# A change to a kernel

A Trainium2 kernel in raw Bass. Each change is traced through the code before it is run; then its result is given, and at the end why.

## The inputs

From the reference program:

~~~python
D_MODEL = 1024
BATCH = 1
SEQ = 1024
DEPTH = 1
DEC_BATCH = 8
DEC_SEQ = 16
PAST_LEN = 256
CHUNK = 64
QBLK = 128
H_A = 8
DH_A = 64
FOX_W = H_A * DH_A
H_B = 4
DK_B = 128
DV_B = 256
GLA_K = H_B * DK_B
GLA_V = H_B * DV_B
GLA_RANK = 16
GLA_TAU = 16
D_FF = 2816
CONV_W = 3
PLE_DIM = 256
LN_EPS = 1e-5
ALPHA = (2 * DEPTH) ** 0.25
BETA = (8 * DEPTH) ** -0.25
IN_SIZES = (FOX_W, FOX_W, FOX_W, H_A, GLA_K, GLA_K, GLA_V, GLA_V, GLA_RANK, D_MODEL, D_MODEL)
D_IN = FOX_W * 3 + H_A + GLA_K * 2 + GLA_V * 2 + GLA_RANK + D_MODEL * 2
kernel_name = "fox_gla_convffn_deepnorm_stream_step"
_drawn_inputs = setup_inputs
def setup_inputs(seed: int = 0) -> dict:
    key = jax.random.key(seed)
    ks = jax.random.split(key, 32)
    def nrm(k, shape, scale):
        return jax.random.normal(k, shape, jnp.float32) * scale
    D = D_MODEL
    return {
        "x_prompt": nrm(ks[0], (BATCH, SEQ, D), 1.0),
        "x_sample": nrm(ks[1], (DEC_BATCH, DEC_SEQ, D), 1.0),
        "cache_fox_k": nrm(ks[2], (DEPTH, DEC_BATCH, PAST_LEN, H_A, DH_A), 1.0),
        "cache_fox_v": nrm(ks[3], (DEPTH, DEC_BATCH, PAST_LEN, H_A, DH_A), 1.0),
        "cache_fox_logf": jax.nn.log_sigmoid(nrm(ks[4], (DEPTH, DEC_BATCH, PAST_LEN, H_A), 1.0) + 3.0),
        "state_gla": nrm(ks[5], (DEPTH, DEC_BATCH, H_B, DK_B, DV_B), 0.1),
        "cache_ffn_conv": nrm(ks[6], (DEPTH, DEC_BATCH, CONV_W - 1, 2 * D_FF), 1.0),
        "p_prompt": nrm(ks[7], (DEPTH, BATCH, SEQ, PLE_DIM), 1.0),
        "p_sample": nrm(ks[8], (DEPTH, DEC_BATCH, DEC_SEQ, PLE_DIM), 1.0),
        "w_in": nrm(ks[9], (DEPTH, D, D_IN), D ** -0.5),
        "b_fgate": jax.random.uniform(ks[10], (DEPTH, H_A), jnp.float32, 1.0, 4.0),
        "w_a2": nrm(ks[11], (DEPTH, GLA_RANK, GLA_K), GLA_RANK ** -0.5),
        "b_a2": nrm(ks[12], (DEPTH, GLA_K), 0.1),
        "g_gla": 1.0 + nrm(ks[13], (DEPTH, GLA_V), 0.05),
        "w_a_out": nrm(ks[14], (DEPTH, FOX_W, D), FOX_W ** -0.5),
        "w_b_out": nrm(ks[15], (DEPTH, GLA_V, D), GLA_V ** -0.5),
        "w_o": nrm(ks[16], (DEPTH, D, D), D ** -0.5 * BETA),
        "ln1_g": 1.0 + nrm(ks[17], (DEPTH, D), 0.05),
        "ln1_b": nrm(ks[18], (DEPTH, D), 0.02),
        "w_up": nrm(ks[19], (DEPTH, D, 2 * D_FF), D ** -0.5),
        "conv_w": nrm(ks[20], (DEPTH, CONV_W, 2 * D_FF), CONV_W ** -0.5),
        "conv_b": nrm(ks[21], (DEPTH, 2 * D_FF), 0.02),
        "w_down": nrm(ks[22], (DEPTH, D_FF, D), D_FF ** -0.5 * BETA),
        "ln2_g": 1.0 + nrm(ks[23], (DEPTH, D), 0.05),
        "ln2_b": nrm(ks[24], (DEPTH, D), 0.02),
        "w_pl": nrm(ks[25], (DEPTH, PLE_DIM, D), PLE_DIM ** -0.5 * BETA),
        "w_plg": nrm(ks[26], (DEPTH, D, D), D ** -0.5),
        "ln3_g": 1.0 + nrm(ks[27], (DEPTH, D), 0.05),
        "ln3_b": nrm(ks[28], (DEPTH, D), 0.02),
    }
def setup_inputs(seed=0):
    import zlib
    import numpy as np
    out = dict(_drawn_inputs(seed))
    spreads = {}
    factors = {'cache_fox_logf': 6.366,
     'state_gla': 3.613,
     'g_gla': 6.581,
     'ln1_b': 2.852,
     'conv_b': 6.448,
     'ln2_b': 2.945,
     'ln3_b': 2.741}
    for name, (base, spread) in spreads.items():
        noise = np.random.default_rng([zlib.crc32(name.encode()), seed]).standard_normal(out[name].shape)
        drawn = base * np.exp(spread * noise) if base else spread * noise
        out[name] = __import__('jax').numpy.asarray(drawn.astype(out[name].dtype))
    for name, factor in factors.items():
        out[name] = (out[name] * factor).astype(out[name].dtype)
    return out
~~~

## The kernel

This version passes the check below. Parts that the changes do not touch are left out, as marked.

~~~python
from contextlib import ExitStack
import numpy as np
import concourse.bass as bass
from concourse import mybir
F32 = mybir.dt.float32
F32R = mybir.dt.float32r
U32 = mybir.dt.uint32
ALU = mybir.AluOpType
ACT = mybir.ActivationFunctionType
AX = mybir.AxisListType
P = 128
D = 1024
KT = D // P
SEQ, DEC_B, DEC_T = 1024, 8, 16
PAST = 256
T = SEQ + DEC_B * DEC_T
NP = SEQ // P
NT = T // P
THIRD = T // 3
H_A, DH = 8, 64
H_B, DK, DV = 4, 128, 256
# ... lines 22 to 31 left out
W_SLOTS = 4
# ... lines 33 to 67 left out
def build(nc, x_prompt, x_sample, cache_fox_k, cache_fox_v, cache_fox_logf, state_gla, cache_ffn_conv,
# ... lines 69 to 72 left out
    with ctx:
# ... lines 74 to 90 left out
        off = {}
# ... lines 92 to 98 left out
        e = place(e, ("R1", 9216), ("R2", 9216), ("R3", 9216), ("R4", 9216))
        off["R5"] = e
        place(off["R1"], ("xh", 9216), ("xl", 9216))
# ... lines 102 to 114 left out
        place(off["R1"], ("qq0", SEQ), ("kk0", SEQ), ("qc0", SEQ), ("qq1", SEQ), ("kk1", SEQ), ("qc1", SEQ),
# ... lines 116 to 129 left out
        e = place(off["R3"], ("qb", 1152), ("kb", 1152), ("zb", 1152), ("b", 1152), ("X", 2 * 1152),
                  ("ks", 1152), ("AT", 1152), ("vb", 2304), ("St", 768), ("S0", 2048), ("ktok", 1024),
                  ("ksm", 1024), ("qsm", 1152), ("on", 768), ("scan", 1152), ("a1T", 1152), ("wa2", 512),
                  ("sq", 256), ("obT", 2304))
        off["qs"] = off["zb"]
        assert e <= M_ALL, e
# ... lines 136 to 142 stand in the diff
        off["woh0"] = off["ringh"]
        place(off["R2"], ("wol1", 4096), ("woh1", 4096), ("b1", 1024))
        off["x1h"], off["x1l"] = off["mh"], off["ml"]
        place(off["R2"], ("hh", 2304), ("hl", 2304), ("wdr", 2048), ("wdh", 2048))
# ... lines 147 to 157 left out
        def named(name, base, *dims, kind=F32):
            t = nc.alloc_sbuf_tensor_at(name, [P, int(np.prod(dims))], kind, offset=SB_BASE + 4 * base)
            v = t[:, :]
            if len(dims) == 2:
                v = v.rearrange("p (a b) -> p a b", a=dims[0])
            if len(dims) == 3:
                v = v.rearrange("p (a b c) -> p a b c", a=dims[0], b=dims[1])
            return v
        def rounded(name, base, *dims):
            return named(name, base, *dims, kind=F32R)
# ... lines 168 to 179 left out
        xh, xl = rounded("x_hi", off["xh"], 3, KT, THIRD), rounded("x_lo", off["xl"], 3, KT, THIRD)
        def x_tile(x, n):
            return x[:, n // 3, :, n % 3 * P:(n % 3 + 1) * P]
        ring, ringh, ringl = (v.rearrange("p s (k c) -> p s k c", k=KT) for v in (
            named("ring_raw", off["ring"], W_SLOTS, KT * P), rounded("ring_hi", off["ringh"], W_SLOTS, KT * P),
            rounded("ring_lo", off["ring"], W_SLOTS, KT * P)))
# ... lines 186 to 197 left out
        TURN_X2 = [6, 7, 8, 3, 4, 5, 0, 1, 2]
# ... lines 199 to 207 left out
        vfr, vfh, vfl = (k(n, off[o], KT, W_VF) for k, n, o in ((named, "vf_raw", "vfr"), (rounded, "vf_hi", "vfh"), (rounded, "vf_lo", "vfr")))
# ... lines 209 to 212 left out
        negC, negCr = negCs[64:64 + H_A, 0:SEQ], rounded("negC_r", off["negCs"], 2176)
        negCh, negCl = negCr[64:64 + H_A, SEQ:2 * SEQ], negCr[96:96 + H_A, 0:SEQ]
        qhi, khi = rounded("q_hi", off["qhi"], SEQ), rounded("k_hi", off["khi"], SEQ)
        qlo, klo = ([rounded(f"{n}_lo{j}", off[f"{n}T"] + j * T, SEQ) for j in range(4)] for n in "qk")
        sets = [[rounded(f"{n}{i}", off[f"{n}{i}"], SEQ) for n in ("qq", "kk", "qc", "kc")] for i in range(3)]
        E = [named(f"e{i}", off[f"e{i}"], 1024) for i in range(3)]
        PL = [rounded(f"p_lo{i}", off[f"e{i}"], 1024) for i in range(3)]
        PH = [rounded(f"p_hi{i}", off[f"ph{i}"], 1024) for i in range(3)]
        VH = [rounded(f"v_hi{i}", off["vset"] + 1040 * i, NP, DH + 1) for i in range(2)]
        VL = [rounded(f"v_lo{i}", off["vset"] + 1040 * i + 520, NP, DH + 1) for i in range(2)]
        idr, causr = rounded("identity_r", off["idr"], P), rounded("causal_r", off["causr"], P)
# ... lines 224 to 226 left out
        mparts, mhl = at(off["mparts"], 2, NP), rounded("m_hi_lo", off["mhl"], NP, 2)
# ... lines 228 to 234 left out
        qb, kb, zb, b16, qs = (at(off[n], T) for n in ("qb", "kb", "zb", "b", "qs"))
# ... lines 236 to 242 left out
        on = at(off["on"], 3, DV)
        a1T = at(off["a1T"], T)[32:32 + RANK]
        a1s = at(off["negCs"], T)[32:32 + RANK]
# ... lines 246 to 254 stand in the diff
        woh = [rounded(f"wo_hi{c}", off[f"woh{c}"], KT, 512) for c in range(2)]
        wol = [rounded(f"wo_lo{c}", off[f"wol{c}"], KT, 512) for c in range(2)]
        x1 = at(off["x1"], NT, D)
        x1h, x1l = rounded("x1_hi", off["x1h"], KT, T), rounded("x1_lo", off["x1l"], KT, T)
# ... lines 259 to 262 left out
        ob_out = nc.dram_tensor("branch_b", (P, H_B, 2, T), F32).ap()
        rawu = named("up_raw", off["ring"], 2, 2, KT * P).rearrange("p e v (k c) -> p e v k c", k=KT)
        wuh = rounded("up_hi", off["ringh"], 2, 2, KT * P).rearrange("p e v (k c) -> p e v k c", k=KT)
        wul = rounded("up_lo", off["ring"], 2, 2, KT * P).rearrange("p e v (k c) -> p e v k c", k=KT)
        rawd = named("down_raw", off["wdr"], 2, D)
        wdh, wdl = rounded("down_hi", off["wdh"], 2, D), rounded("down_lo", off["wdr"], 2, D)
        hh, hl = rounded("h_hi", off["hh"], 2, T), rounded("h_lo", off["hl"], 2, T)
# ... lines 270 to 272 left out
        plgh, plgl = rounded("plg_hi", off["plgh"], KT, D), rounded("plg_lo", off["plgr"], KT, D)
        plh, pll = rounded("pl_hi", off["plh"], 2, D), rounded("pl_lo", off["plr"], 2, D)
# ... lines 275 to 277 left out
        pTh, pTl = rounded("p_hi", off["pTh"], 3, 2, P), rounded("p_lo", off["pTl"], 3, 2, P)
        x2h = [rounded(f"x2_hi{i}", off[o], KT, P) for i, o in enumerate(("wdr", "hh"))]
        x2l = [rounded(f"x2_lo{i}", off[o], KT, P) for i, o in enumerate(("wdh", "hl"))]
# ... lines 281 to 284 left out
        def take(pe, key):
            n = len(turn)
            turn[key] = n
# ... lines 288 to 290 left out
        def filled(key):
            return full[turn[key] % 4]
        def drained(key):
            return free[turn[key] % 4]
        def count(key):
            return turn[key] // 4 + 1
        def product(eng, key):
            eng.wait_ge(filled(key), count(key))
            return ps[:, turn[key] % 4, :]
        def copied(eng, *keys):
            last = {}
            for k in keys:
                last[turn[k] % 4] = max(last.get(turn[k] % 4, 0), count(k))
            for s, v in last.items():
                eng.wait_ge(free[s], v)
        def past_pe(eng, *keys):
            last = {}
            for k in keys:
                last[turn[k] % 4] = max(last.get(turn[k] % 4, 0), count(k))
            for s, v in last.items():
                eng.wait_ge(full[s], v)
# ... lines 312 to 333 left out
        def w_cols(w, c0, kt=KT):
# ... lines 335 to 348 left out
        GATES = [("ga", 0), ("ga", 1), ("gb", 0), ("gb", 1)] + [(n, j) for j in range(2, KT) for n in ("ga", "gb")]
# ... lines 350 to 359 left out
        w_index = {c[0]: n for n, c in enumerate(chunks)}
# ... lines 361 to 390 left out
        s_obi = sem("branch_b_in")
        s_oh = sem("branch_hi_ready")
        s_ol2 = sem("branch_lo_ready")
# ... lines 394 to 502 left out
        def _(pe):
# ... lines 504 to 508 left out
            def split_chain(out, w, x, kt=KT):
                pairs = []
                for k in range(kt):
                    pairs += split3(w[0][:, k, :], w[1][:, k, :], x[0](k), x[1](k))
                return chain(out, pairs)
            def thirds(key, chunk, x, kt=KT, lhs=None, first=None, only=range(3)):
# ... lines 515 to 521 stand in the diff
                if chunk is not None:
                    w_last[chunk] = (*key, only[-1])
            def pair_tile(o, chunk, n):
                s0 = w_index[chunk] % W_SLOTS
# ... lines 526 to 529 left out
            def turn_x(key, n, x):
                o = take(pe, (key, n))
                for k in range(KT):
                    m = tr(o[:, k * P:(k + 1) * P], x[:, k * P:(k + 1) * P], ident)
                m.then_inc(filled((key, n)), 1)
            def third_of(a):
                return lambda k, g: a[:, k, g * THIRD:(g + 1) * THIRD]
            x_parts = [lambda k, g, a=a: a[:, g, k, :] for a in (xh, xl)]
# ... lines 538 to 541 left out
            def qa(j, g):
                thirds(("qa", j), ("qa", j), x_parts, only=(g,))
# ... lines 544 to 589 left out
            def turn_k(n):
# ... lines 591 to 595 left out
                m.then_inc(filled(("kt", n)), 1)
# ... lines 597 to 685 left out
            def turn_again(n):
                pe.wait_ge(s_xt[n], 32)
                turn_x("xT2", n, xs2[n])
# ... lines 689 to 721 left out
            pe.wait_ge(s_ex, NT_S)
            pe.wait_ge(s_oe, 2 * H_A)
            pe.wait_ge(s_cols, 48)
            past_keys(0)
# ... lines 726 to 731 stand in the diff
                    turn_again(TURN_X2[b])
                if b < DEC_B:
                    sample_scores(b)
                if 1 <= b <= DEC_B:
                    sample_turn(b - 1)
                if b in QB_EARLY:
                    g = QB_EARLY[b]
                    copied(pe, *[("xT2", n) for n in range(3 * g, 3 * g + 3)])
                    thirds(("qb", 0), ("qb", 0), x_parts, only=(g,))
                if 2 <= b <= DEC_B + 1:
# ... lines 742 to 754 stand in the diff
                       start=True, stop=True).then_inc(filled(("la", h, g)), 1)
                thirds(("rb", h, 0), ("rb", h, 0), x_parts)
                thirds(("rb", h, 1), ("rb", h, 1), x_parts)
# ... lines 758 to 764 left out
                def level(l):
# ... lines 766 to 768 left out
                    else:
                        a, c = kb, qb
                    o = take(pe, ("lv", h, l, 0))
                    for n in range(NP):
                        t = slice(n * P, (n + 1) * P)
# ... lines 774 to 786 left out
                def fill(n):
                    for name, i, g in fillers(h, n):
                        thirds((name, i), (name, i), x_parts, only=(g,))
# ... lines 790 to 799 left out
                for n in range(NP):
                    o = take(pe, ("u", h, n))
                    mm(o[:, 0:DV], ktok[:, n, :], vb[:, n, :], start=True, stop=True).then_inc(filled(("u", h, n)), 1)
                    t = slice(n * P, (n + 1) * P)
# ... lines 804 to 819 left out
                for c in range(4):
                    o = take(pe, ("us", h, c))
                    for b in range(2):
                        m = mm(o[:, b * DV:(b + 1) * DV], ksm[:, 2 * c + b, :], vb[:, NP, :], start=True, stop=True)
# ... lines 824 to 836 stand in the diff
                for k in range(KT):
                    m = tr(o[:, k * P:(k + 1) * P], x1[:, n, k * P:(k + 1) * P], ident)
                m.then_inc(filled(("x1T", n)), 1)
            for c, n in WO_ORDER:
                if c == 0 and n % 3 == 0:
                    pe.wait_ge(s_mt, 3 * (KT - 1) + n // 3 + 1)
                t = slice(n * P, (n + 1) * P)
# ... lines 844 to 853 left out
            def up(j, d, v, g):
# ... lines 855 to 860 left out
                t = slice(g * THIRD, (g + 1) * THIRD)
# ... lines 862 to 866 left out
                chain(bank[:, b, 0:THIRD], pairs).then_inc(up_full[b], 1)
# ... lines 868 to 874 left out
            def down(j, d, half_tiles):
# ... lines 876 to 878 left out
                for w in half_tiles:
                    b, n = dn_use(j, d, w)
                    t, c = slice(w // 2 * P, (w // 2 + 1) * P), slice(w % 2 * 512, (w % 2 + 1) * 512)
# ... lines 882 to 999 left out
        def _(act):
# ... lines 1001 to 1005 left out
            def copy(out, in_, scale=1.0):
                return act.activation(out, in_, ACT.Copy, scale=scale)
            def split_hi(*names):
                for n in names:
                    if n < FIRST_UP:
                        if n >= W_SLOTS:
                            past_pe(act, w_last[chunks[n - W_SLOTS][0]])
                        act.wait_ge(w_in_sem[n % W_SLOTS], 16 * (n // W_SLOTS + 1))
                        if n in (8, 9):
                            act.wait_ge(w_in_sem[1], 16 * 3)
                            act.wait_ge(s_small, 16 * 3)
                            k = slice(4 * (n - 8), 4 * (n - 7))
                            copy(vfh[:, k, :], vfr[:, k, :]).then_inc(s_rh, 1)
                            continue
                        kt = chunks[n][2]
                        copy(ringh[:, n % W_SLOTS, 0:kt], ring[:, n % W_SLOTS, 0:kt]).then_inc(s_rh, 1)
# ... lines 1022 to 1025 left out
            def qa(j, g):
                o = product(act, ("qa", j, g))
                copy(qT[:, j, g * THIRD:(g + 1) * THIRD], o[:, 0:THIRD], DH ** -0.5).then_inc(drained(("qa", j, g)), 1)
# ... lines 1029 to 1163 left out
            def qb_third(h, g):
                o = product(act, ("qb", h, g))
                copy(qb[:, g * THIRD:(g + 1) * THIRD], o[:, 0:THIRD], DK ** -0.5).then_inc(drained(("qb", h, g)), 1)
            def gate_third(name, j, g):
                o = product(act, (name, j, g))
                act.activation({"ga": gate_a, "gb": gate_b}[name][:, j, g * THIRD:(g + 1) * THIRD], o[:, 0:THIRD], ACT.Sigmoid)\
                    .then_inc(drained((name, j, g)), 1)
# ... lines 1171 to 1184 left out
            for h in range(H_B):
# ... lines 1186 to 1195 left out
                if h:
                    past_pe(act, ("lv", h - 1, 6, 1))
# ... lines 1198 to 1210 left out
                for c in range(2):
                    if h:
                        act.wait_ge(s_obs, 16 * h)
                    for g in range(3):
                        o = product(act, ("rb", h, c, g))
                        act.activation(obT[:, c, g * THIRD:(g + 1) * THIRD], o[:, 0:THIRD], ACT.Silu)\
                            .then_inc(drained(("rb", h, c, g)), 1)
                    split_hi(m + 5 + c)
# ... lines 1219 to 1225 left out
                split_hi(m + 7, m + 8)
                def fill(n):
                    for name, i, g in fillers(h, n):
                        if name == "qb":
                            qb_third(i, g)
                        if name == "ga":
                            gate_third(name, i, g)
                            if g == 2:
                                split_hi(w_index[(name, i)] + 3)
                fill(-1)
                for n in range(NT):
# ... lines 1237 to 1241 left out
                    if n >= 3:
                        past_pe(act, ("ot", h, n - 3))
                    act.activation(on[:, n % 3, :], o[:, 0:DV], ACT.Copy, scale=rstd[:, n:n + 1])\
# ... lines 1245 to 1271 stand in the diff
                    act.wait_ge(s_mr, n + 1)
                    t = slice(g * THIRD, (g + 1) * THIRD)
                    copy(mh[:, j, t], gate_a[:, j, t]).then_inc(s_mh, 1)
                split_hi(w_index[("yb", j)] + 3)
                if j >= 4:
                    i = w_index[("yb", j)] % W_SLOTS
                    act.wait_ge(s_wo[0], 16)
                    past_pe(act, w_last[("yb", j)])
# ... lines 1280 to 1286 left out
            for n in range(NT):
                if n == 3:
                    past_pe(act, ("wo", 0, NT - 1))
# ... lines 1290 to 1305 left out
            def halves(j, d):
                more = d != NC_FF - 1
                for v in range(2):
                    act.wait_ge(s_cg, 4 * j + 2 * d + v + 1)
                    u = U[:, v, :]
                    for g in range(3):
# ... lines 1312 to 1316 left out
                        if g < 2:
                            copy(u[:, 2 + g * THIRD:2 + (g + 1) * THIRD], bank[:, b, 0:THIRD]).then_inc(up_free[b], 1)
                        else:
                            copy(u[:, 2 + 2 * THIRD:2 + SEQ], bank[:, b, 0:SEQ - 2 * THIRD])
                            copy(u[:, 2 + SEQ:146 + SEQ].rearrange("p (b t) -> p b t", t=18)[:, :, 2:18],
                                 bank[:, b, SEQ - 2 * THIRD:THIRD].rearrange("p (b t) -> p b t", t=16)).then_inc(up_free[b], 1)
# ... lines 1323 to 1378 left out
        def _(dve):
# ... lines 1380 to 1386 left out
            def rows(ap, n, w):
                return ap.rearrange("p (n w) -> p n w", w=w)[:, 0:n]
            def split_lo(*names):
                for n in names:
                    if n < FIRST_UP:
                        dve.wait_ge(s_rh, n + 1)
                        if n in (8, 9):
                            k = slice(4 * (n - 8), 4 * (n - 7))
                            dve.tensor_tensor(vfl[:, k, :], vfr[:, k, :], vfh[:, k, :].bitcast(F32), ALU.subtract).then_inc(s_rl, 1)
                            continue
                        i, kt = n % W_SLOTS, chunks[n][2]
                        dve.tensor_tensor(ringl[:, i, 0:kt], ring[:, i, 0:kt], ringh[:, i, 0:kt].bitcast(F32), ALU.subtract)\
                            .then_inc(s_rl, 1)
            turned = [0]
            def x_lo(key, *tiles):
                for n in tiles:
# ... lines 1403 to 1405 left out
                    dve.tensor_tensor(x_tile(xl, n), o.rearrange("p (k t) -> p k t", k=KT), x_tile(xh, n).bitcast(F32),
                                      ALU.subtract).then_inc(drained((key, n)), 1)
# ... lines 1408 to 1427 left out
            for j in range(4):
                for g in range(3):
                    o = product(dve, ("ka", j, g))
                    dve.tensor_copy(kT[:, j, g * THIRD:(g + 1) * THIRD], o[:, 0:THIRD]).then_inc(drained(("ka", j, g)), 1)
# ... lines 1432 to 1448 left out
            dve.tensor_tensor_scan(negC, one[0:H_A, :].to_broadcast([H_A, SEQ]), o[0:H_A, 0:SEQ], 0.0,
                                   ALU.mult, ALU.subtract).then_inc(drained(("fT", 0)), 1)
# ... lines 1451 to 1453 left out
            for n in range(NT):
# ... lines 1455 to 1457 left out
                dve.tensor_copy(kst[:, n % 4, :], o[:, 0:512]).then_inc(drained(("kt", n)), 1)
# ... lines 1459 to 1476 left out
            def join_max(h):
# ... lines 1478 to 1481 left out
                link(dve.tensor_scalar(mhl[:, :, 0], mparts[:, 0, :], -1.0, None, ALU.mult))
                stt(mhl[:, :, 1], mparts[:, 0, :], -1.0, mhl[:, :, 0].bitcast(F32), ALU.mult, ALU.subtract).then_inc(s_mlo, 1)
# ... lines 1484 to 1499 left out
            for t in range(NT_S):
# ... lines 1501 to 1508 left out
                if s == 3 and h + 1 < H_A:
                    v_lo(h + 1)
                if s == 3 and h % 2 == 1 and h + 3 < H_A:
# ... lines 1512 to 1520 stand in the diff
                    split_lo(12, 13)
                if b >= 3:
                    o = product(dve, ("soT", b - 3))
# ... lines 1524 to 1526 left out
                if b < 6:
                    x_lo("xT2", TURN_X2[b])
                if b < DEC_B:
                    o = product(dve, ("ss", b))
                    q, qi = slice(b % 2, b % 2 + 1), slice(b % 4, b % 4 + 1)
# ... lines 1532 to 1536 left out
                    stt(nm[:, q], mx[:, q], mxb[:, q], neg1, ALU.max, ALU.mult).then_inc(s_smx, 1)
                if 2 <= b <= DEC_B + 1:
                    o = product(dve, ("spv", b - 2))
                    if b >= 4:
                        past_pe(dve, ("soT", b - 4))
                    q = slice((b - 2) % 4, (b - 2) % 4 + 1)
                    stt(om[:, b % 2, :], o[:, 0:512], ri[:, q], omask, ALU.mult, ALU.mult)\
                        .then_inc(drained(("spv", b - 2)), 1)
                if b < DEC_B:
                    q = slice(b % 2, b % 2 + 1)
                    dve.wait_ge(s_exs, b + 1)
                    dve.tensor_tensor(ri[:, qi], rs[:, q], rsb[:, q], ALU.add).then_inc(drained(("ss", b)), 1)
                    copied(dve, ("ss", b))
                    link(dve.reciprocal(ri[:, qi], ri[:, qi]))
# ... lines 1551 to 1568 stand in the diff
                dve.tensor_tensor_scan(b16, scanm, zb, 0.0, ALU.mult, ALU.add).then_inc(s_bsc, 1)
                dve.wait_ge(s_bsc, h + 1)
                if h:
                    past_pe(dve, ("kst", h - 1, 1))
                bp, bs = rows(b16[:, 0:SEQ], NP, P), rows(b16[:, SEQ:T], DEC_B, DEC_T)
                kp_, ks_ = rows(ks[:, 0:SEQ], NP, P), rows(ks[:, SEQ:T], DEC_B, DEC_T)
# ... lines 1575 to 1578 left out
                dve.tensor_tensor(qs, qb, X[:, 1, :], ALU.mult).then_inc(s_qs, 1)
                dve.tensor_tensor(ks, ks, kb, ALU.mult).then_inc(s_ksr, 1)
                dve.wait_ge(s_qs, h + 1)
                split_lo(m + 5)
                def level_log(l):
                    if l >= 2:
                        past_pe(dve, ("lv", h, l - 2, 0))
                        if l - 2 >= 3:
                            past_pe(dve, ("lv", h, l - 2, 1))
# ... lines 1588 to 1594 left out
                def level_scale(l):
# ... lines 1596 to 1598 left out
                    v = [a[:, 0:t].rearrange("p (n a j) -> p n a j", a=2, j=hf) for a in (X[:, l % 2, :], kb, qb)]
                    dve.tensor_tensor(v[0][:, :, 0, :], v[0][:, :, 0, :], v[1][:, :, 0, :], ALU.mult)
                    dve.tensor_tensor(v[0][:, :, 1, :], v[0][:, :, 1, :], v[2][:, :, 1, :], ALU.mult).then_inc(s_xm, 1)
                def level_take(l):
# ... lines 1603 to 1606 left out
                    dve.copy_predicated(rows(AT[:, 0:SEQ], NP, P), mask.rearrange("p (a t) -> p a t", a=1).to_broadcast([P, NP, P]),
                                        rows(o, NP, P)).then_inc(drained(("lv", h, l, 0)), 1)
# ... lines 1609 to 1616 left out
                dve.tensor_copy(ktok, rows(o, NP, P)).then_inc(drained(("kst", h, 0)), 1)
                o = product(dve, ("kst", h, 1))
                dve.tensor_tensor(ksm, o[:, 0:P].rearrange("p (a t) -> p a t", a=1).to_broadcast([P, DEC_B, P]),
                                  bmask.rearrange("p (b a) -> p b a", a=1).to_broadcast([P, DEC_B, P]), ALU.mult)\
# ... lines 1621 to 1623 left out
                for l in range(8):
# ... lines 1625 to 1629 left out
                    if l == 1:
                        split_lo(m + 6)
                def out_turned(n):
                    o = product(dve, ("ot", h, n))
                    for c in range(2):
                        v = obT[:, c, n * P:(n + 1) * P]
                        ins = stt(v, o[:, c * P:(c + 1) * P], ggla[:, 2 * h + c:2 * h + c + 1], v, ALU.mult, ALU.mult)
                    ins.then_inc(drained(("ot", h, n)), 1)
                for n in range(NP):
                    o = product(dve, ("u", h, n))
                    if n >= 2:
                        past_pe(dve, ("o", h, n - 2))
# ... lines 1642 to 1645 left out
                    else:
                        copied(dve, ("u", h, n - 1))
                        ins = stt(St[:, (n + 1) % 3, :], St[:, n % 3, :], dl[:, n:n + 1], o[:, 0:DV], ALU.mult, ALU.add)
# ... lines 1649 to 1651 left out
                    if n == 0:
                        split_lo(m + 7)
                    if n == 1:
                        split_lo(m + 8)
                    for name, i, g in fillers(h, n):
                        if name == "kb":
                            kb_third(i, g)
                        if (name, g) == ("ga", 2):
                            split_lo(w_index[(name, i)] + 3)
                out_turned(NP - 2)
                past_pe(dve, ("o", h, NP))
                for c in range(4):
                    o = product(dve, ("us", h, c))
                    for b in range(2):
                        v = S0[:, 2 * c + b, :]
                        ins = stt(v, v, dl[:, 8 + 2 * c + b:9 + 2 * c + b], o[:, b * DV:(b + 1) * DV], ALU.mult, ALU.add)
# ... lines 1668 to 1695 stand in the diff
                dve.tensor_tensor(ml[:, j, t], gate_a[:, j, t], mh[:, j, t].bitcast(F32), ALU.subtract).then_inc(s_mt, 1)
            def wo_lo(q, c, i):
                dve.wait_ge(s_woh, q + 1)
                k = slice(2 * i, 2 * i + 2)
                dve.tensor_tensor(wol[c][:, k, :], wor[c][:, k, :], woh[c][:, k, :].bitcast(F32), ALU.subtract).then_inc(s_wol, 1)
            for j in range(KT):
                for g in range(3):
                    o = product(dve, ("yb", j, g))
                    copied(dve, ("gb", j, g))
                    v = gate_b[:, j, g * THIRD:(g + 1) * THIRD]
                    dve.tensor_tensor(v, o[:, 0:THIRD], v, ALU.mult).then_inc(drained(("yb", j, g)), 1)
                    if 3 * j + g >= 1:
                        merged_lo(3 * j + g - 1)
                split_lo(w_index[("yb", j)] + 3)
                if j >= 5:
                    wo_lo(j - 5, 0, w_index[("yb", j - 1)] % W_SLOTS)
            merged_lo(3 * KT - 1)
            wo_lo(3, 0, w_index[("yb", KT - 1)] % W_SLOTS)
# ... lines 1714 to 1721 left out
            def centred(z, q, gain):
                return stt(z, z, mv[:, q, 0:1], gain, ALU.subtract, ALU.mult)
            def scaled(z, q, bias):
                return stt(z, z, lrs[:, q:q + 1], bias, ALU.mult, ALU.add)
            def normed(z, out, gain, bias):
                q = (norms[0] - 1) % 4
                dve.wait_ge(s_var, norms[0])
                link(stt(z, z, mv[:, q, 0:1], gain, ALU.subtract, ALU.mult))
                dve.wait_ge(s_rst, NT * H_B + norms[0])
                return stt(out, z, lrs[:, q:q + 1], bias, ALU.mult, ALU.add)
            def x1_lo(n):
                dve.wait_ge(s_xh, n + 1)
                o = product(dve, ("x1T", n))
                t = slice(n * P, (n + 1) * P)
                dve.tensor_tensor(x1l[:, :, t], o.rearrange("p (k t) -> p k t", k=KT), x1h[:, :, t].bitcast(F32),
                                  ALU.subtract).then_inc(drained(("x1T", n)), 1)
            def add_x(c, n):
                o = product(dve, ("wo", c, n))
                z = x1[:, n, c * 512:(c + 1) * 512]
                stt(z, z, ALPHA, o[:, 0:512], ALU.mult, ALU.add).then_inc(drained(("wo", c, n)), 1)
# ... lines 1742 to 1745 left out
            def x1_scaled(n):
                dve.wait_ge(s_rst, NT * H_B + n + 1)
# ... lines 1748 to 1775 left out
            def convolve(j, d, v):
# ... lines 1777 to 1783 left out
                dve.tensor_scalar(yv, u[:, 0:1168], w[0], w[3], ALU.mult, ALU.add).then_inc(s_cv1, 1)
                dve.wait_ge(s_cv1, 4 * j + 2 * d + v + 1)
                stt(yv, u[:, 1:1169], w[1], yv, ALU.mult, ALU.add).then_inc(s_cv2, 1)
                dve.wait_ge(s_cv2, 4 * j + 2 * d + v + 1)
                stt(yv, u[:, 2:1170], w[2], yv, ALU.mult, ALU.add).then_inc(s_conv, 1)
# ... lines 1789 to 1797 left out
            def halves(j, d):
# ... lines 1799 to 1823 left out
                dve.tensor_tensor(y[:, 0, 0:1168], y[:, 0, 0:1168], y[:, 1, 0:1168], ALU.mult).then_inc(s_hm, 1)
# ... lines 1825 to 1829 left out
                dve.tensor_tensor(rows(hl[:, e, SEQ:T], DEC_B, DEC_T), rows(y[:, 0, SEQ + 2:SEQ + 146], DEC_B, 18)[:, :, 0:DEC_T],
                                  rows(hh[:, e, SEQ:T].bitcast(F32), DEC_B, DEC_T), ALU.subtract).then_inc(s_hl, 1)
# ... lines 1832 to 1839 left out
            def scale(z, i, bias):
                dve.wait_ge(s_rst, NT * H_B + i + 1)
# ... lines 1842 to 1863 left out
            def third_a(n):
# ... lines 1865 to 1869 left out
                else:
                    o = product(dve, ("pp", n))
                    dve.tensor_tensor(z, o, z, ALU.mult).then_inc(drained(("pp", n)), 1)
# ... lines 1873 to 1919 left out
            dve.wait_ge(s_rst, NT * H_B + i + 1)
            dve.wait_ge(s_mx, NR * H_A + i + 1)
            for c in range(2):
                cc = slice(c * 512, (c + 1) * 512)
                stt(z[:, cc], z[:, cc], lrs[:, i % 4:i % 4 + 1], b3[:, cc], ALU.mult, ALU.add).then_inc(s_y, 1)
        @block.gpsimd
        def _(pool):
# ... lines 1927 to 1957 left out
            def store_pair(j):
                pool.wait_ge(s_rsi, 80 * (j + 1))
                pool.tensor_tensor(oab, oab, rbb, ALU.mult).then_inc(s_oam, 1)
# ... lines 1961 to 2011 left out
            past_pe(pool, *[("xT2", n) for n in range(NT)])
            pool.memset(qsm, 0.0).then_inc(s_pool, 1)
            for h in range(H_B):
# ... lines 2015 to 2023 left out
                for n in range(NT):
                    pool.wait_ge(s_ssq, NT * h + n + 1)
                    pool.tensor_scalar(ms[:, n:n + 1], ss[:, n:n + 1], 1.0 / DV, LN_EPS, ALU.mult, ALU.add).then_inc(s_msq, 1)
# ... lines 2027 to 2030 left out
                copied(pool, *[("us", h, c) for c in range(4)])
                pool.dma_start(st_s[0].rearrange("b h c v -> h c b v")[h], S0).then_inc(s_ost, 16)
                copied(pool, *[("ot", h, n) for n in range(NT)])
# ... lines 2034 to 2042 stand in the diff
                    copied(pool, ("ya", j, g), ("yb", j, g))
                    pool.tensor_tensor(gate_a[:, j, t], gate_a[:, j, t], gate_b[:, j, t], ALU.add).then_inc(s_mr, 1)
            norms = [0]
            def row_rstd():
# ... lines 2047 to 2051 left out
                pool.wait_ge(s_msq, NT * H_B + i + 1)
# ... lines 2053 to 2055 left out
            past_pe(pool, ("wo", 0, NT - 1))
# ... lines 2057 to 2062 left out
            def gather(j, d, v):
# ... lines 2064 to 2067 left out
                pool.tensor_tensor(cn[:, v, 0:2], u[:, SEQ:SEQ + 2], one.to_broadcast([P, 2]), ALU.mult)
# ... lines 2069 to 2104 left out
            pool.wait_ge(s_ost, 32 * H_B)
# ... lines 2106 to 2108 left out
        def _(sp):
            def load(n):
                name, src, kt = chunks[n]
# ... lines 2112 to 2317 left out
~~~

## The check

Each version is built for the chip and then run in the instruction-level simulator with its race detector on. The run must end, and the outputs must be finite and agree with the reference within bounds. A version can fail by a data race, a semaphore race, a deadlock, NaN or inf, wrong values, a read of memory that it has not written, or a refusal by the build. The simulator fills memory that was never written with NaN and refuses most reads of bytes that still belong to an earlier tile. The race detector takes semaphore waits and drains, with what follows from them, as order. Queue order serves between TensorE's matmuls and transposes, except in the row-tile case below; on another engine it does not order a compute instruction's write after an earlier compute instruction's read, whatever the distance. It also counts as data races, when nothing orders them, two engines on one PSUM bank and 32-partition quadrant, reads included; two matmuls from different row tiles of one tiling mode into one bank and quadrant; and two Pool instructions in which different Q7 cores both read or both write the same 16 partitions, the cores being counted from each operand's start partition. A wait on an engine's compute instruction covers its earlier compute instructions. Most reads of SBUF or PSUM bytes last written under another tensor's name are refused, padding included.

## Change 1, to the kernel above

~~~diff
--- before.py
+++ after.py
@@ -136,7 +136,7 @@
         off["gate_a"], off["gate_b"] = off["R3"], off["R4"]
         off["oal"], off["oah"] = off["R5"], off["R1"]
         off["obl"] = off["R2"]
-        off["obh0"], off["obh1"] = off["R1"] + 4608, off["R1"]
+        off["obh"] = off["R1"]
         off["mh"], off["ml"] = off["gate_b"], off["gate_a"]
         off["x1"] = off["R1"]
         place(off["R5"], ("wol0", 4096), ("g1", 1024))
@@ -246,9 +246,10 @@
         wa2 = at(off["wa2"], 512)[32:32 + RANK]
         sq = at(off["sq"], 256)
         obT = at(off["obT"], 2, T)
-        oar, oah, oal = named("oa_raw", off["oal"], 4, T), rounded("oa_hi", off["oah"], 4, T), rounded("oa_lo", off["oal"], 4, T)
-        obr, obl = named("ob_raw", off["obl"], KT, T), rounded("ob_lo", off["obl"], KT, T)
-        obh = [rounded("ob_hi0", off["obh0"], 4, T), rounded("ob_hi1", off["obh1"], 4, T)]
+        oar, oal = named("oa_raw", off["oal"], 4, T), rounded("oa_lo", off["oal"], 4, T)
+        oah = rounded("oa_hi", off["oah"], 3, KT, THIRD)
+        obr, obl = named("ob_raw", off["obl"], 3, KT, THIRD), rounded("ob_lo", off["obl"], 3, KT, THIRD)
+        obh = rounded("ob_hi", off["obh"], 3, KT, THIRD)
         gate_a, gate_b = named("gate_a", off["gate_a"], KT, T), named("gate_b", off["gate_b"], KT, T)
         mh, ml = rounded("merged_hi", off["mh"], KT, T), rounded("merged_lo", off["ml"], KT, T)
         wor = [named(f"wo_raw{c}", off[f"wol{c}"], KT, 512) for c in range(2)]
@@ -515,7 +516,7 @@
                 w = weights(pe, chunk) if lhs is None else lhs
                 for g in only:
                     if first is not None and key[-1] == 0:
-                        pe.wait_ge(s_ol2, first + 4 * g)
+                        pe.wait_ge(s_ol2, first[g])
                     o = take(pe, (*key, g))
                     split_chain(o[0:w[0].shape[-1], 0:THIRD], w, [lambda k, a=a: a(k, g) for a in x], kt)\
                         .then_inc(filled((*key, g)), 1)
@@ -726,6 +727,8 @@
             for b in range(DEC_B + 3):
                 if b + 1 < DEC_B:
                     past_keys(b + 1)
+                if b == DEC_B + 2:
+                    thirds(("kb", 0), ("kb", 0), x_parts, only=(1,))
                 if b >= 3:
                     sample_out(b - 3)
                 if b < 6:
@@ -742,13 +745,14 @@
                     sample_v(b - 2)
             for n in TURN_X2[6:]:
                 turn_again(n)
-            copied(pe, *[("xT2", n) for n in range(NT)])
+            thirds(("kb", 0), ("kb", 0), x_parts, only=(2,))
+            copied(pe, *[("xT2", n) for n in TURN_X2[6:]])
             pe.wait_ge(s_b, 16 * 2)
             pe.wait_ge(s_a1, 1)
             for h in range(H_B):
                 if h == 0:
                     thirds(("qb", h), ("qb", h), x_parts, only=(0,))
-                    thirds(("kb", h), ("kb", h), x_parts)
+                    thirds(("kb", h), ("kb", h), x_parts, only=(0,))
                 for g in range(3):
                     o = take(pe, ("la", h, g))
                     mm(o[:, 0:THIRD], wa2[:, h * P:(h + 1) * P], a1T[:, g * THIRD:(g + 1) * THIRD],
@@ -824,13 +828,20 @@
                     m.then_inc(filled(("us", h, c)), 1)
                     if c < 2:
                         turn_out(NP - 1 + c)
-            for name, j in GATES[2:]:
+            for name, j in GATES[2:-3]:
                 thirds((name, j), (name, j), x_parts)
+            for g in range(3):
+                for name, j in GATES[-3:]:
+                    thirds((name, j), (name, j), x_parts, only=(g,))
+            oa_parts = [lambda k, g: oah[:, g, k, :], third_of(oal)]
+            ob_parts = [lambda k, g: obh[:, g, (k + 4) % KT, :], lambda k, g: obl[:, g, k, :]]
+            for j in range(KT - 3):
+                thirds(("ya", j), ("ya", j), oa_parts, kt=4, first=[4, 12, 20])
+            for g in range(3):
+                for j in range(KT - 3, KT):
+                    thirds(("ya", j), ("ya", j), oa_parts, kt=4, only=(g,))
             for j in range(KT):
-                thirds(("ya", j), ("ya", j), [third_of(oah), third_of(oal)], kt=4, first=4)
-            for j in range(KT):
-                thirds(("yb", j), ("yb", j), [lambda k, g: third_of(obh[k // 4])(k % 4, g), third_of(obl)],
-                       first=20)
+                thirds(("yb", j), ("yb", j), ob_parts, first=[28, 32, 36])
             def turn_x1(n):
                 pe.wait_ge(s_x1, n + 1)
                 o = take(pe, ("x1T", n))
@@ -1245,27 +1256,48 @@
                         .then_inc(drained(("o", h, n)), 1)
                     fill(n)
             act.wait_ge(s_ost, 32 * H_B)
-            for name, j in GATES[2:]:
+            for name, j in GATES[2:-3]:
                 for g in range(3):
                     gate_third(name, j, g)
                 split_hi(w_index[(name, j)] + 3)
+            def oa_hi(g):
+                past_pe(act, ("gb", KT - 1, g))
+                for k in range(4):
+                    copy(oah[:, g, k, :], oar[:, k, g * THIRD:(g + 1) * THIRD]).then_inc(s_oh, 1)
+            def ob_hi(g, rows):
+                for k in rows:
+                    copy(obh[:, g, (k + 4) % KT, :], obr[:, g, k, :]).then_inc(s_oh, 1)
+            ya, yb = w_index[("ya", 0)], w_index[("yb", 0)]
+            for i in range(3):
+                gate_third(*GATES[i - 3], 0)
+            split_hi(ya)
             act.wait_ge(s_oai, 16)
-            past_pe(act, ("gb", KT - 1, 2))
+            gate_third(*GATES[-3], 1)
+            oa_hi(0)
+            gate_third(*GATES[-2], 1)
+            act.wait_ge(s_obi, 16)
+            ob_hi(0, range(4))
+            gate_third(*GATES[-1], 1)
+            gate_third(*GATES[-3], 2)
+            oa_hi(1)
+            gate_third(*GATES[-2], 2)
+            act.wait_ge(s_obi, 32)
+            ob_hi(1, range(4))
+            split_hi(ya + 1)
+            gate_third(*GATES[-1], 2)
+            oa_hi(2)
+            split_hi(ya + 2)
+            for j in range(KT - 3):
+                past_pe(act, ("ya", j, 2))
+                split_hi(ya + j + 3)
+                if j == 1:
+                    act.wait_ge(s_obi, 48)
+                    ob_hi(2, range(4))
+            split_hi(yb)
             for g in range(3):
-                for k in range(4):
-                    t = slice(g * THIRD, (g + 1) * THIRD)
-                    copy(oah[:, k, t], oar[:, k, t]).then_inc(s_oh, 1)
-            for j in range(KT):
-                past_pe(act, ("ya", j, 2))
-                split_hi(w_index[("ya", j)] + 3)
-                if j == 3:
-                    act.wait_ge(s_obi, 64)
-                if j >= 4:
-                    copy(obh[0][:, j - 4, :], obr[:, j - 4, :]).then_inc(s_oh, 1)
-            for g in range(3):
-                for k in range(4):
-                    t = slice(g * THIRD, (g + 1) * THIRD)
-                    copy(obh[1][:, k, t], obr[:, k + 4, t]).then_inc(s_oh, 1)
+                past_pe(act, ("ya", KT - 1, g))
+                ob_hi(g, range(4, KT))
+            split_hi(yb + 1, yb + 2)
             for j in range(KT):
                 for g in range(3):
                     n = 3 * j + g
@@ -1512,9 +1544,14 @@
                     qk_lo((h + 3) // 2)
                 if s == 0 and h in (3, 5, 7):
                     row_scale((h - 3) // 2)
+            def kb_third(h, g):
+                o = product(dve, ("kb", h, g))
+                dve.tensor_copy(kb[:, g * THIRD:(g + 1) * THIRD], o[:, 0:THIRD]).then_inc(drained(("kb", h, g)), 1)
             for b in range(DEC_B + 3):
                 if b == 2:
                     row_scale(3)
+                if b == DEC_B + 2:
+                    kb_third(0, 1)
                 if b == 3:
                     dve.wait_ge(s_oas2, 32 * 2 * H_A)
                 if b == DEC_B:
@@ -1551,18 +1588,16 @@
             copied(dve, *[("soT", b) for b in range(DEC_B)])
             split_lo(14)
             x_lo("xT2", *TURN_X2[6:])
+            kb_third(0, 2)
             dve.wait_ge(s_qbd, DEC_B)
             dve.wait_ge(s_b, 16 * 2)
             dve.wait_ge(s_cols, 48)
             dve.wait_ge(s_oas2, 32 * 2 * H_A + 16)
-            def kb_third(h, g):
-                o = product(dve, ("kb", h, g))
-                dve.tensor_copy(kb[:, g * THIRD:(g + 1) * THIRD], o[:, 0:THIRD]).then_inc(drained(("kb", h, g)), 1)
             for h in range(H_B):
                 m = 12 + 6 * h
                 split_lo(m + 3)
-                for g in range(3) if h == 0 else ():
-                    kb_third(h, g)
+                if h == 0:
+                    kb_third(h, 0)
                 split_lo(m + 4)
                 dve.wait_ge(s_lnz, h + 1)
                 link(stt(zb, zb, 0.0, X[:, 0, :], ALU.min, ALU.subtract))
@@ -1668,28 +1703,46 @@
                     ins.then_inc(drained(("us", h, c)), 1)
                     if c < 2:
                         out_turned(NP - 1 + c)
-            for key in GATES[2:]:
+            for key in GATES[2:-3]:
                 split_lo(w_index[key] + 3)
-            def branch_lo(i, lo, raw, hi):
-                dve.wait_ge(s_oh, i + 1)
+            branch = [0]
+            def branch_lo(lo, raw, hi):
+                branch[0] += 1
+                dve.wait_ge(s_oh, branch[0])
                 dve.tensor_tensor(lo, raw, hi.bitcast(F32), ALU.subtract).then_inc(s_ol2, 1)
+            def oa_lo(g):
+                t = slice(g * THIRD, (g + 1) * THIRD)
+                for k in range(4):
+                    branch_lo(oal[:, k, t], oar[:, k, t], oah[:, g, k, :])
+            def ob_lo(g, rows):
+                for k in rows:
+                    branch_lo(obl[:, g, k, :], obr[:, g, k, :], obh[:, g, (k + 4) % KT, :])
+            def times_gate(j, g):
+                o = product(dve, ("ya", j, g))
+                copied(dve, ("ga", j, g))
+                v = gate_a[:, j, g * THIRD:(g + 1) * THIRD]
+                dve.tensor_tensor(v, o[:, 0:THIRD], v, ALU.mult).then_inc(drained(("ya", j, g)), 1)
+            ya, yb = w_index[("ya", 0)], w_index[("yb", 0)]
+            split_lo(ya)
+            oa_lo(0)
+            ob_lo(0, range(4))
+            oa_lo(1)
+            ob_lo(1, range(4))
+            split_lo(ya + 1)
+            oa_lo(2)
+            split_lo(ya + 2)
+            for j in range(KT - 3):
+                for g in range(3):
+                    times_gate(j, g)
+                split_lo(ya + j + 3)
+                if j == 1:
+                    ob_lo(2, range(4))
+            split_lo(yb)
             for g in range(3):
-                for k in range(4):
-                    t = slice(g * THIRD, (g + 1) * THIRD)
-                    branch_lo(4 * g + k, oal[:, k, t], oar[:, k, t], oah[:, k, t])
-            for j in range(KT):
-                for g in range(3):
-                    o = product(dve, ("ya", j, g))
-                    copied(dve, ("ga", j, g))
-                    v = gate_a[:, j, g * THIRD:(g + 1) * THIRD]
-                    dve.tensor_tensor(v, o[:, 0:THIRD], v, ALU.mult).then_inc(drained(("ya", j, g)), 1)
-                split_lo(w_index[("ya", j)] + 3)
-                if j >= 4:
-                    branch_lo(8 + j, obl[:, j - 4, :], obr[:, j - 4, :], obh[0][:, j - 4, :])
-            for g in range(3):
-                for k in range(4):
-                    t = slice(g * THIRD, (g + 1) * THIRD)
-                    branch_lo(16 + 4 * g + k, obl[:, 4 + k, t], obr[:, 4 + k, t], obh[1][:, k, t])
+                for j in range(KT - 3, KT):
+                    times_gate(j, g)
+                ob_lo(g, range(4, KT))
+            split_lo(yb + 1, yb + 2)
             def merged_lo(n):
                 j, t = n // 3, slice(n % 3 * THIRD, (n % 3 + 1) * THIRD)
                 dve.wait_ge(s_mh, n + 1)
@@ -2034,9 +2087,10 @@
                 pool.dma_start(ob_out[:, h], obT).then_inc(s_obs, 16)
             pool.wait_ge(s_obs, 16 * H_B)
             pool.dma_start(oar, oa_out).then_inc(s_oai, 16)
-            past_pe(pool, ("gb", KT - 1, 2))
-            for h in range(H_B):
-                pool.dma_start(obr[:, 2 * h:2 * h + 2, :], ob_out[:, h]).then_inc(s_obi, 16)
+            for g in range(3):
+                past_pe(pool, ("gb", KT - 1, g))
+                pool.dma_start(obr[:, g], ob_out.rearrange("p h c t -> p (h c) t")[:, :, g * THIRD:(g + 1) * THIRD])\
+                    .then_inc(s_obi, 16)
             for j in range(KT):
                 for g in range(3):
                     t = slice(g * THIRD, (g + 1) * THIRD)
~~~

### Trace

1. Hunks, in diff order:
 - Offsets: `obh0`/`obh1` become one `obh` at R1.
 - Views: `oah`, `obr`, `obl` and `obh` become [3, KT, THIRD]. `oar` and `oal` stay [4, T].
 - `thirds`: the threshold becomes `first[g]`.
 - PE sample loop: kb(0,1) is issued at b=10, kb(0,2) after the loop, kb(0,0) in its old place. The `copied` wait shrinks to `TURN_X2[6:]`.
 - PE gates, ya, yb: the last three gates and the last three ya chunks run third by third.
 - Act: new order of `gate_third`, `split_hi`, `oa_hi`, `ob_hi`; waits on `s_obi` at 16, 32, 48.
 - DVE: `kb_third` moves up; `branch_lo` keeps its own counter; ya is regrouped.
 - Pool: four loads of `obr` by head become three by third, each incrementing `s_obi` by 16.

2. Space. 3·8·384 = 9216 words, so `obh` fills R1 and `obr`/`obl` fill R2, each exactly the length of its region. `xh` and `xl` have the same [3, KT, THIRD] layout at the same bases, so third g of a new view covers third g of x. `oah` uses rows 0..3 of each third. `obh` puts k=0..3 at rows 4..7, and k=4..7 at rows 0..3.

3. Does any matmul still read x when third g is overwritten? For the last gates the PE runs g=0: gb6, ga7, gb7; then g=1; then g=2. All earlier gates precede them. `past_pe(act, ("gb", KT - 1, g))` therefore covers the last reader of `xh` third g, as matmuls complete in order. Pool makes the same wait before `obr[:, g]` lands on `xl` third g.

4. Does `ob_hi(g, range(4, KT))` overwrite `oah` too early? It follows `past_pe(act, ("ya", KT - 1, g))`. PE issues ya5, ya6, ya7 for that g after all of ya0..4, so every reader is past. The DVE's own read of `oah` in `oa_lo(g)` is older than those matmuls through `s_ol2`. Both are closed by that wait.

5. Counts of `s_oh`. Act: oa0 gives 4, ob0 8, oa1 12, ob1 16, oa2 20, ob2 (inside j==1) 24, then the upper rows 28, 32, 36. DVE calls `branch_lo` in the same sequence, so its counter matches: first call waits 1, the thirteenth (ob1) 13, the last 36. `first=[4, 12, 20]` names the ends of oa0, oa1, oa2; `first=[28, 32, 36]` names the ends of the upper thirds, with the lower rows already in. All agree.

6. Weight slots. With G the index of gb6, ya is G+3. The gate loop ends at ga6, whose `split_hi(... + 3)` is G+2. `split_hi(ya)` reuses ga6's slot, ya+1 gb6's, ya+2 ga7's, and ya+3 (j=0) gb7's. Trip j=4 does ya+7; then `yb`, yb+1 and yb+2 reuse ya4, ya5, ya6, taking yb as ya+8. `w_last` ends at third 2 for each. For kb0 the last third issued is 0, and `w_last` holds that one. DVE's `split_lo` order is the same.

7. Is kb(0,1) issued before its x tiles are ready? `TURN_X2` turns 6,7,8 and 3,4,5 at b=0..5, and DVE does `x_lo` for b<6. The printed `split_lo(12, 13)` sits in or near `b == DEC_B`, after those. If kb0 is chunk 13, its weight wait lies behind `x_lo`; the chunk list and `weights` are left out. The `copied` in `QB_EARLY` is a second cover, its trips not printed. DVE takes kb(0,1) before soT(7), as PE issues them. Nothing printed contradicts the early writes into `kb`; the earlier owners of those bytes in R3 are left out.

8. Deadlock in the gate order? Number the takes gb6,0 as 0 through gb7,2 as 8. Take 5 (gb7,1) needs take 1 (ga7,0) drained; take 8 needs take 4 (ga7,1) drained. Act drains 0, 1, 2, then 3, then 4 after `oa_hi(0)`, and only then waits on `s_obi`. DMA 0 needs only gb7,0. DMA 1 needs gb7,1, which needs take 1. No cycle closes. In the ya tail, DVE drains 5, 6, 7 of a third before `ob_lo(g)`, so act's `past_pe` can always be met.

9. DMA shapes: `ob_out.rearrange("p h c t -> p (h c) t")` gives [128, 8, 1152]. A slice of 384 matches `obr[:, g]`, [128, 8, 384]. Partition is dim 0, and the rows are contiguous 1536-byte runs. Legal.

10. Does `s_obi >= 16` mean that DMA 0 has landed? Pool's loop is `past_pe(pool, ("gb", KT - 1, g))`, then `pool.dma_start(obr[:, g], ...)` with `.then_inc(s_obi, 16)`. There is no wait on `s_obi` between trips. Act waits 16, copies `obr[:, 0, 0:4]`, waits 32, copies third 1, waits 48, copies third 2. From step 8, gb7,1 needs only take 1 drained, which act does near the start, before `oa_hi(0)`. So DMA 1 can be issued with DMA 0 in flight and act not yet past 16. Even gb7,2 needs only take 4, drained just before the wait at 16, so all three loads can be outstanding.

11. Is there an order between those loads? The Trainium skill, in DMA: Bandwidth & Descriptors, says that completion is not FIFO per issuing engine, and that two in-flight DMAs sharing one semaphore let a wait on 16·(k+1) pass before DMA k has fully landed. Their increments come from up to 16 engines, so 16 may be, say, 12 from DMA 0 and 4 from DMA 1. The wait at 16, and likewise the one at 32, can be met by different increments. Act would then read `obr` third 0 with part of it not landed. The removed code waited once, for the total of 64 over four loads, where no such mix is possible. The final wait at 48 is a total and is sound.

12. Could another wait hold DMA 1 back behind act's? Pool's only guard is `past_pe`, which is on PE's full counts. Nothing in PE's path up to gb7,1 depends on act passing `s_obi`. `gate_third(*GATES[-1], 1)` comes after that wait on act, but it drains take 5, which no take before take 9 needs. The suspicion stays open.

13. Weighing. Layouts, hi/lo counts, slots and bank turns agree. The fault met first is the shared semaphore `s_obi`, with intermediate thresholds over loads that may overlap; it lies in the order itself, whatever timing a run shows. The data race on `obr` has the same root, but the semaphore is the direct report. The hidden aliasing of early `kb` is a smaller risk. Forecast: a semaphore race on `s_obi`.

Verdict before the run: it fails with a semaphore race (chance of passing: 20 in 100).

### Result

The version failed with a semaphore race.

~~~text
SemaphoreRace: Pool (I-15870) increments semaphore 163:branch_b_in from 16 to 32 and is not ordered after Activation (I-12184)'s wait for it >= 16, which can be met by Pool (I-15868) (incremented it to 16) and also by this update: on hardware the wait may pass after either.
~~~

## Trying a fix

Steps 10 and 11 found this. The message's semaphore 163 is `s_obi`: Pool's I-15868 is the third 0 load, I-15870 the third 1 load, I-12184 Activation's wait for 16. A repair must order each load after the previous load's full count; Pool's loop does that for both intermediate waits, 16 and 32.

~~~diff
--- before.py
+++ after.py
@@ -2090,4 +2090,6 @@
             for g in range(3):
                 past_pe(pool, ("gb", KT - 1, g))
+                if g:
+                    pool.wait_ge(s_obi, 16 * g)
                 pool.dma_start(obr[:, g], ob_out.rearrange("p h c t -> p (h c) t")[:, :, g * THIRD:(g + 1) * THIRD])\
                     .then_inc(s_obi, 16)
~~~

With Pool waiting for 16 before the second load and for 32 before the third, each increment comes after those that Activation's earlier wait counted, so no mixed count can meet it. Every total stays as it was. The new wait depends only on a load already issued, so it closes no cycle. What remains is a fault hidden so far, most likely in the early writes to `kb`, whose earlier owners are left out. A pass is likely. Chance of passing: 84 in 100.

The patched version passed the check.

The run confirms that, with Pool waiting for 16 and then 32, the check finds no fault; the patched version was not run on a chip. The patch cures the fault and keeps every hunk of the change. It gives up the overlap between the three `obr` loads. The try said that a repair must order each load after the previous load's full count, which is too strict. With semaphores to spare, one for each load, with Activation waiting for 16 on each, would keep that overlap; no run tried it.

## Why change 1 failed

The rule is in the message, and the Trainium skill's page DMA: Bandwidth & Descriptors has the same arithmetic: a wait for an intermediate count shows that the earlier load has landed only if no increment of a later load can help to fill that count. Before the change, four loads shared `s_obi`, but the only wait on it that the diff removes, `act.wait_ge(s_obi, 64)`, was for their total. By that page a chip could copy rows of `obr` that have not landed.

The trace in hindsight. Step 10 decided it, by showing that load 1 and even load 2 can be issued before Activation passes its wait at 16; steps 11 and 12 added the rule and closed the way out. The pass of the patched version settles, for the simulator, the doubt left in step 7 over the early writes to `kb`, since that code is unchanged there. Step 7 rested on left-out lines (the chunk list, `weights`, the earlier owners in R3); step 6 took the order of the chunks from indices whose list is left out. The `obr` data race in step 13 has the same root and goes with the added wait.

To carry over. When one wait for the total of several DMAs is split into waits for intermediate counts on the same semaphore, check that each later DMA is ordered after the earlier wait, or after the increments which that wait counts; otherwise give each DMA its own semaphore.
